# Reordering of the MoE routing hand-off: router products, top-2 selection, rank sums, the first token gather and the weight split around it

A Trainium2 kernel in raw Bass, reviewed for correctness before it was run.

## The reference

~~~python
import jax
import jax.numpy as jnp
from jax import lax
import numpy as np
D_MODEL = 1024
BATCH = 1
SEQ = 256
DEPTH = 2
GRID_W = 64
N_MIXERS = 2
NORM_EPS = 1e-6
ROPE_THETA = 10000.0
RET_HEADS = 4
RET_DK = 256
RET_DV = 512
RET_QK = RET_HEADS * RET_DK
RET_V = RET_HEADS * RET_DV
RET_CHUNK = 128
ATT_HEADS = 8
ATT_KV_HEADS = 2
ATT_HD = 128
ATT_GROUP = ATT_HEADS // ATT_KV_HEADS
ATT_Q = ATT_HEADS * ATT_HD
ATT_KV = ATT_KV_HEADS * ATT_HD
Q_BLOCK = 128
D_FF = 2816
N_EXPERTS = 8
TOP_K = 2
D_FF_EXPERT = 3584
kernel_name = 'hybrid_retention_gqa_moe_adaln_encoder'
def rmsnorm(x, g):
    x32 = x.astype(jnp.float32)
    y = x32 * lax.rsqrt(jnp.mean(x32 * x32, axis=-1, keepdims=True) + NORM_EPS)
    return y.astype(x.dtype) * g
def modulate(h, shift, scale):
    return h * (1 + scale[:, None, :]) + shift[:, None, :]
def rope_1d(x, pos):
    d = x.shape[-1]
    freqs = ROPE_THETA ** (-jnp.arange(0, d // 2, dtype=jnp.float32) * 2.0 / d)
    ang = pos[:, None] * freqs[None, :]
    cos = jnp.cos(ang)[None, :, None, :].astype(x.dtype)
    sin = jnp.sin(ang)[None, :, None, :].astype(x.dtype)
    x1, x2 = jnp.split(x, 2, axis=-1)
    return jnp.concatenate([x1 * cos - x2 * sin, x1 * sin + x2 * cos], axis=-1)
def axial_rope(x, row, col):
    half = x.shape[-1] // 2
    return jnp.concatenate([rope_1d(x[..., :half], row), rope_1d(x[..., half:], col)], axis=-1)
def grid_positions(seq_len):
    rows = seq_len // GRID_W
    row = jnp.repeat(jnp.arange(rows, dtype=jnp.float32), GRID_W)
    col = jnp.tile(jnp.arange(GRID_W, dtype=jnp.float32), rows)
    return row, col
def chunk_retention(q, k, v, gamma, include_diag):
    bsz, seq, heads, dk = q.shape
    dv = v.shape[-1]
    n = seq // RET_CHUNK
    log_g = jnp.log(gamma)
    idx = jnp.arange(RET_CHUNK, dtype=jnp.float32)
    diff = idx[:, None] - idx[None, :]
    mask = diff >= 0 if include_diag else diff > 0
    d_intra = jnp.where(mask[None], jnp.exp(jnp.maximum(diff, 0.0)[None] * log_g[:, None, None]), 0.0).astype(q.dtype)
    xi = jnp.exp((idx[:, None] + 1.0) * log_g[None, :]).astype(q.dtype)
    zeta = jnp.exp((RET_CHUNK - 1.0 - idx[:, None]) * log_g[None, :]).astype(q.dtype)
    chunk_decay = jnp.exp(RET_CHUNK * log_g).astype(q.dtype)
    qc = q.reshape(bsz, n, RET_CHUNK, heads, dk)
    kc = k.reshape(bsz, n, RET_CHUNK, heads, dk)
    vc = v.reshape(bsz, n, RET_CHUNK, heads, dv)
    scores = jnp.einsum('bnihd,bnjhd->bnhij', qc, kc) * d_intra[None, None]
    y_intra = jnp.einsum('bnhij,bnjhe->bnihe', scores, vc)
    def step(state, inp):
        q_i, k_i, v_i = inp
        y_cross = jnp.einsum('bihd,bhde->bihe', q_i, state) * xi[None, :, :, None]
        state = state * chunk_decay[None, :, None, None] + jnp.einsum('bjhd,bjhe->bhde', k_i * zeta[None, :, :, None], v_i)
        return state, y_cross
    xs = (jnp.moveaxis(qc, 1, 0), jnp.moveaxis(kc, 1, 0), jnp.moveaxis(vc, 1, 0))
    state0 = jnp.zeros((bsz, heads, dk, dv), q.dtype)
    _, y_cross = lax.scan(step, state0, xs)
    y = y_intra + jnp.moveaxis(y_cross, 0, 1)
    return y.reshape(bsz, seq, heads, dv)
def retention_mixer(h, w_in, decay_logit, gn_g, w_out, row, col):
    bsz, seq, _ = h.shape
    proj = h @ w_in
    q, k, v, g = jnp.split(proj, [RET_QK, 2 * RET_QK, 2 * RET_QK + RET_V], axis=-1)
    q = axial_rope(q.reshape(bsz, seq, RET_HEADS, RET_DK), row, col)
    k = axial_rope(k.reshape(bsz, seq, RET_HEADS, RET_DK), row, col) * (RET_DK ** -0.5)
    v = v.reshape(bsz, seq, RET_HEADS, RET_DV)
    gamma = jax.nn.sigmoid(decay_logit.astype(jnp.float32))
    fwd = chunk_retention(q, k, v, gamma[0], True)
    bwd = jnp.flip(chunk_retention(jnp.flip(q, 1), jnp.flip(k, 1), jnp.flip(v, 1), gamma[1], False), 1)
    y = (fwd + bwd).astype(jnp.float32)
    mu = jnp.mean(y, axis=-1, keepdims=True)
    var = jnp.mean(jnp.square(y - mu), axis=-1, keepdims=True)
    y = ((y - mu) * lax.rsqrt(var + NORM_EPS)).reshape(bsz, seq, RET_V).astype(h.dtype) * gn_g
    return (jax.nn.silu(g) * y) @ w_out
def gqa_mixer(h, w_qkv, q_norm_g, k_norm_g, w_out, row, col):
    bsz, seq, _ = h.shape
    proj = h @ w_qkv
    q, k, v = jnp.split(proj, [ATT_Q, ATT_Q + ATT_KV], axis=-1)
    q = axial_rope(rmsnorm(q.reshape(bsz, seq, ATT_HEADS, ATT_HD), q_norm_g), row, col)
    k = axial_rope(rmsnorm(k.reshape(bsz, seq, ATT_KV_HEADS, ATT_HD), k_norm_g), row, col)
    v = v.reshape(bsz, seq, ATT_KV_HEADS, ATT_HD)
    nb = seq // Q_BLOCK
    qb = q.reshape(bsz, nb, Q_BLOCK, ATT_KV_HEADS, ATT_GROUP, ATT_HD).transpose(1, 0, 2, 3, 4, 5)
    scale = ATT_HD ** -0.5
    def block(q_blk):
        s = jnp.einsum('bqkgd,bskd->bkgqs', q_blk, k).astype(jnp.float32) * scale
        p = jax.nn.softmax(s, axis=-1).astype(v.dtype)
        return jnp.einsum('bkgqs,bskd->bqkgd', p, v)
    o = lax.map(block, qb)
    o = o.transpose(1, 0, 2, 3, 4, 5).reshape(bsz, seq, ATT_Q)
    return o @ w_out
def swiglu(h, w_gate, w_up, w_down):
    return (jax.nn.silu(h @ w_gate) * (h @ w_up)) @ w_down
def moe_swiglu(h, w_router, b_router, w_gate, w_up, w_down):
    logits = (h @ w_router).astype(jnp.float32) + b_router.astype(jnp.float32)
    top_v, top_i = lax.top_k(logits, TOP_K)
    top_w = jax.nn.softmax(top_v, axis=-1)
    combine = jnp.sum(jax.nn.one_hot(top_i, N_EXPERTS, dtype=jnp.float32) * top_w[..., None], axis=-2).astype(h.dtype)
    out = jnp.zeros_like(h)
    for e in range(N_EXPERTS):
        out = out + combine[..., e:e + 1] * swiglu(h, w_gate[e], w_up[e], w_down[e])
    return out
def setup_inputs(seed: int = 0) -> dict:
    key = jax.random.key(seed)
    ks = iter(jax.random.split(key, 40))
    D = D_MODEL
    def nrm(shape, scale):
        return jax.random.normal(next(ks), shape, jnp.float32) * scale
    def gain(n):
        return 1.0 + nrm((n,), 0.02)
    a = 5.0 + jnp.arange(RET_HEADS, dtype=jnp.float32)
    base_logit = jnp.log(2.0 ** a - 1.0)
    inp = {}
    inp['x'] = nrm((BATCH, SEQ, D), 1.0)
    inp['c'] = nrm((BATCH, D), 1.0)
    inp['l0_ada_w'] = nrm((D, 6 * D), 0.5 * D ** -0.5)
    inp['l0_ada_b'] = nrm((6 * D,), 0.01)
    inp['l0_norm1_g'] = gain(D)
    inp['l0_norm2_g'] = gain(D)
    inp['l0_ret_w_in'] = nrm((D, 2 * RET_QK + 2 * RET_V), D ** -0.5)
    inp['l0_ret_decay_logit'] = base_logit[None, :] + nrm((2, RET_HEADS), 0.01)
    inp['l0_ret_gn_g'] = gain(RET_V)
    inp['l0_ret_w_out'] = nrm((RET_V, D), RET_V ** -0.5)
    inp['l0_ffn_w_gate'] = nrm((D, D_FF), D ** -0.5)
    inp['l0_ffn_w_up'] = nrm((D, D_FF), D ** -0.5)
    inp['l0_ffn_w_down'] = nrm((D_FF, D), D_FF ** -0.5)
    inp['l1_ada_w'] = nrm((D, 6 * D), 0.5 * D ** -0.5)
    inp['l1_ada_b'] = nrm((6 * D,), 0.01)
    inp['l1_norm1_g'] = gain(D)
    inp['l1_norm2_g'] = gain(D)
    inp['l1_attn_w_qkv'] = nrm((D, ATT_Q + 2 * ATT_KV), D ** -0.5)
    inp['l1_attn_q_norm_g'] = gain(ATT_HD)
    inp['l1_attn_k_norm_g'] = gain(ATT_HD)
    inp['l1_attn_w_out'] = nrm((ATT_Q, D), ATT_Q ** -0.5)
    inp['l1_moe_w_router'] = nrm((D, N_EXPERTS), D ** -0.5)
    inp['l1_moe_b_router'] = nrm((N_EXPERTS,), 0.01)
    inp['l1_moe_w_gate'] = nrm((N_EXPERTS, D, D_FF_EXPERT), D ** -0.5)
    inp['l1_moe_w_up'] = nrm((N_EXPERTS, D, D_FF_EXPERT), D ** -0.5)
    inp['l1_moe_w_down'] = nrm((N_EXPERTS, D_FF_EXPERT, D), D_FF_EXPERT ** -0.5)
    inp['final_ada_w'] = nrm((D, 2 * D), 0.5 * D ** -0.5)
    inp['final_ada_b'] = nrm((2 * D,), 0.01)
    inp['final_norm_g'] = gain(D)
    return inp
def reference(x, c, l0_ada_w, l0_ada_b, l0_norm1_g, l0_norm2_g, l0_ret_w_in, l0_ret_decay_logit, l0_ret_gn_g, l0_ret_w_out, l0_ffn_w_gate, l0_ffn_w_up, l0_ffn_w_down, l1_ada_w, l1_ada_b, l1_norm1_g, l1_norm2_g, l1_attn_w_qkv, l1_attn_q_norm_g, l1_attn_k_norm_g, l1_attn_w_out, l1_moe_w_router, l1_moe_b_router, l1_moe_w_gate, l1_moe_w_up, l1_moe_w_down, final_ada_w, final_ada_b, final_norm_g):
    seq = x.shape[1]
    row, col = grid_positions(seq)
    c_act = jax.nn.silu(c)
    layers = [
        (l0_ada_w, l0_ada_b, l0_norm1_g, l0_norm2_g,
         (l0_ret_w_in, l0_ret_decay_logit, l0_ret_gn_g, l0_ret_w_out),
         (l0_ffn_w_gate, l0_ffn_w_up, l0_ffn_w_down)),
        (l1_ada_w, l1_ada_b, l1_norm1_g, l1_norm2_g,
         (l1_attn_w_qkv, l1_attn_q_norm_g, l1_attn_k_norm_g, l1_attn_w_out),
         (l1_moe_w_router, l1_moe_b_router, l1_moe_w_gate, l1_moe_w_up, l1_moe_w_down)),
    ]
    for i in range(DEPTH):
        ada_w, ada_b, n1, n2, mix_p, ffn_p = layers[i]
        mod = c_act @ ada_w + ada_b
        sh1, sc1, g1, sh2, sc2, g2 = jnp.split(mod, 6, axis=-1)
        h = modulate(rmsnorm(x, n1), sh1, sc1)
        if i % N_MIXERS == 0:
            m = retention_mixer(h, *mix_p, row, col)
        else:
            m = gqa_mixer(h, *mix_p, row, col)
        x = x + g1[:, None, :] * m
        h = modulate(rmsnorm(x, n2), sh2, sc2)
        if i % 2 == 0:
            f = swiglu(h, *ffn_p)
        else:
            f = moe_swiglu(h, *ffn_p)
        x = x + g2[:, None, :] * f
    fmod = c_act @ final_ada_w + final_ada_b
    fsh, fsc = jnp.split(fmod, 2, axis=-1)
    return modulate(rmsnorm(x, final_norm_g), fsh, fsc)
_drawn_inputs = setup_inputs
def setup_inputs(seed=0):
    import zlib
    import numpy as np
    out = dict(_drawn_inputs(seed))
    spreads = {}
    factors = {'l0_ada_b': 3.97,
     'l0_norm1_g': 5.802,
     'l0_norm2_g': 5.995,
     'l0_ret_gn_g': 6.686,
     'l1_ada_b': 4.733,
     'l1_norm1_g': 8.0,
     'l1_norm2_g': 18.632,
     'l1_attn_q_norm_g': 8.0,
     'l1_attn_k_norm_g': 8.0,
     'l1_moe_b_router': 29.209,
     'final_ada_b': 4.39,
     'final_norm_g': 7.756}
    for name, (base, spread) in spreads.items():
        noise = np.random.default_rng([zlib.crc32(name.encode()), seed]).standard_normal(out[name].shape)
        drawn = base * np.exp(spread * noise) if base else spread * noise
        out[name] = jnp.asarray(drawn.astype(out[name].dtype))
    for name, factor in factors.items():
        out[name] = (out[name] * factor).astype(out[name].dtype)
    return out
~~~

## The kernel before

This version passed the check below.

Parts that the change does not touch are left out, as marked.

~~~python
from contextlib import ExitStack
import numpy as np
import concourse.bass as bass
from concourse import mybir
P = 128
D = 1024
SEQ = 256
TT = SEQ // P
KT = D // P
GRID_W = 64
RH, RDK, RDV = 4, 256, 512
RQK, RV = RH * RDK, RH * RDV
W_IN = 2 * RQK + 2 * RV
AH, AKV, AHD = 8, 2, 128
QKV = (AH + 2 * AKV) * AHD
FF = 2816
E = 8
FE = 3584
EPS = 1e-6
ROPE_THETA = 10000.0
F32 = mybir.dt.float32
F32R = mybir.dt.float32r
I32 = mybir.dt.int32
U32 = mybir.dt.uint32
ALU = mybir.AluOpType
ACT = mybir.ActivationFunctionType
AX = mybir.AxisListType
UW = 2048
RING = 6
HRING = 3
CB = 512
U_RET = 0
N_IN = W_IN // CB
U_ROUT = U_RET + 2 * N_IN
FCH = 256
N_FF = FF // FCH
OUT_ORDER = ((0, 0), (0, 1), (0, 2), (1, 0), (1, 1), (1, 2), (0, 3), (1, 3))
U_FF = U_ROUT + 2 * (RV // CB)
U_QKV = U_FF + 3 * N_FF
QKV_ORDER = (2, 0, 1)
AQ_BANK = (7, 3, 2, 3, 2)
O_BANK = (7, 3, 7, 3, 7, 3, 7, 4)
QKV_BANK = ((0, 1), (2, 4), (0, 1))
U_AOUT = U_QKV + 2 * (QKV // CB)
U_MOE = U_AOUT + 2 * (D // CB)
ECH = 512
N_EC = FE // ECH
UNITS_ITEM = 6 * N_EC
U_END = U_MOE + E * UNITS_ITEM
SLOTS = 128
NOWHERE = 4096
N_TAB = 16
AC = 512
AK = KT // 2
A_IN = 8
A_FIN = A_IN
A_L1 = A_FIN + 4
A_FF = A_L1
A_AT = A_FF + N_FF - 1
A_END = A_AT + 2
HALF = D // 2
C_ID = 0
C_ONE = C_ID + P
C_EPS = C_ONE + P
C_TRI = C_EPS + 8
C_IOTA = C_TRI + P
C_RC = C_IOTA + P
C_RS = C_RC + TT * 2 * 64
C_AC = C_RS + TT * 2 * 64
C_AS = C_AC + TT * 2 * 32
C_N = C_AS + TT * 2 * 32
# ... lines 72 to 98 left out
def encoder(nc, x, l0_ada_w, l0_ada_b, l0_norm2_g, l0_ret_w_in, l0_ret_decay_logit,
# ... lines 100 to 104 left out
    with ctx:
# ... lines 106 to 114 left out
        def sem(name):
            return ctx.enter_context(nc.semaphore(name))
# ... lines 117 to 155 left out
        R = top[0]
        KW = 256
# ... lines 158 to 239 left out
        bank = ctx.enter_context(nc.psum_tensor("bank", [P, 8, 512], F32))
        fin_dram = nc.dram_tensor("fin_rows", [1, 2 * D], F32, kind="Internal").ap()
        h_dram = nc.dram_tensor("h_rows", [SEQ, D], F32, kind="Internal").ap()
        y_dram = nc.dram_tensor("y_rows", [2 * SEQ, D], F32, kind="Internal").ap()
# ... lines 244 to 407 left out
        COL_BANK = (4, 3)
# ... lines 409 to 415 left out
        def _(sp):
# ... lines 417 to 440 left out
            def load_ada(c, half, w, bias, col, more=0):
                sp.wait_ge(a_free[half], c + 1 + more)
                sp.dma_start(ada_w[:, half], rows(w)[:, AK * half:AK * half + AK, bass.ds(col, AC)]).then_inc(a_load[half], 16)
                if half == 0:
                    sp.dma_start(ada_b[0:1, :], bias.unsqueeze(0)[:, bass.ds(col, AC)]).then_inc(a_load[half], 16)
            def load_pre(half, k):
                src = rows(l0_ada_w)[:, k, 0:2 * D].rearrange("p (s n) -> p s n", s=2)
# ... lines 448 to 555 left out
        def _(pool):
# ... lines 557 to 604 left out
            for n, tab in ((1, ktab), (0, qtab)):
                gain = again[:, n, :].rearrange("p (f s i) -> p f s i", f=2, s=2)
                for i, c0 in enumerate((C_AC, C_AS)):
                    for t in range(TT):
                        trig = cst[:, c0 + t * 64:c0 + (t + 1) * 64].rearrange("p (f i) -> p f i", f=2)
                        nc.gpsimd.tensor_tensor(tab[:, i, t, :].rearrange("p (f s i) -> p f s i", f=2, s=2), gain,
                                                trig.unsqueeze(2).to_broadcast([P, 2, 2, 32]), ALU.mult).then_inc(tab_done, 1)
            pool.wait_ge(tr_done, 12)
            pool.dma_start(normg[:, :], l1_norm2_g.partition_broadcast(P)).then_inc(g_in, 16)
# ... lines 614 to 617 left out
            pool.dma_start(normg[:, :], final_norm_g.partition_broadcast(P)).then_inc(g_in, 16)
            pool.wait_ge(r_mm, 1)
            nc.gpsimd.memset(moe[:, :, :], 0.0).then_inc(m_zero, 1)
            yv = y_dram.rearrange("(r t p) d -> r p t d", r=2, p=P)
            pool.wait_ge(m_zero, 1)
            for r in range(2):
                pool.dma_start(yv[r], moe[:, :, :]).then_inc(y_zero, 16)
            pool.wait_ge(hrow_out, 32)
            pool.wait_ge(r_meta, 1)
            passes = pool.value_load(meta[0:1, 2 * N_TAB:2 * N_TAB + 1], min_val=E, max_val=E + 3)
# ... lines 628 to 669 left out
        def _(act):
# ... lines 671 to 700 left out
            def high_T(s, tiles=(0, 1)):
                for i in range(2 * tiles[0], 2 * tiles[-1] + 2):
                    act.wait_ge(tr_done, 4 * s + i + 1)
                    t, g = i // 2, i % 2
                    nc.scalar.copy(hT_hi[:, 4 * g:4 * g + 4, t * P:(t + 1) * P],
                                   bank[:, 4 + i, :].rearrange("p (k n) -> p k n", k=4)).then_inc(hT_hi_done, 1)
            act.wait_ge(c_in, 16)
            nc.scalar.activation(cact[:, :], vecs[:, 0, :], ACT.Silu).then_inc(c_act, 1)
# ... lines 709 to 731 left out
            PAIRS = [(0, 1), (2, 4), (5, 6)]
# ... lines 733 to 869 left out
            with act.Fori(1, (N_FF - 1) // 2) as it:
                f_chunk(it, 0, True)
                f_chunk(it, 1, True)
            high(U_QKV - 1)
            ada_high(A_AT - 2)
# ... lines 875 to 948 left out
            for h in range(AH):
# ... lines 950 to 958 left out
                if h == 4:
                    act.wait_ge(r_in, 32)
                    nc.scalar.copy(wr_hl[:, :, 0:E], wr[:, :, :]).then_inc(r_w, 1)
                if h == AH - 2:
                    high_o(3)
            nc.scalar.activation(warm[:, 3:4], eps, ACT.Sqrt)
            o_take(AH - 1)
            def copy_rows(t):
                act.wait_ge(h_ready, 2 * 3 + t + 1)
                act.dma_start(h_dram[t * P:(t + 1) * P, :], hs[:, t, :]).then_inc(hrow_out, 16)
                nc.scalar.copy(hh[:, t, :], hs[:, t, :]).then_inc(hh_done, 1)
            def high_e(b, more=0, occ=0):
                act.wait_ge(w_load[b % RING], 32 * (b // RING + 1) + occ * 32)
                nc.scalar.copy(hi_e(b), stage[:, b % RING, :]).then_inc(hi_done, 1)
            high_e(U_MOE)
            norm(3, (10, 12), (0,))
            copy_rows(0)
            high_T(3, (0,))
            norm(3, (10, 12), (1,))
            high_T(3, (1,))
            copy_rows(1)
            act.wait_ge(w_used, RING + U_AOUT + 4)
            high_e(U_MOE + 1)
            high_e(U_MOE + 2)
            act.wait_ge(r_d, 1)
            nc.scalar.activation(rsm[:, :, 5, 0:1], rsm[:, :, 4, 0:1], ACT.Exp).then_inc(r_e, 1)
            high_e(U_MOE + 3)
            act.wait_ge(hl_done, 2)
            act.wait_ge(hrow_out, 32)
            high_e(U_MOE + 4)
            def take_gathered(w):
                act.wait_ge(gath, w * 2 + 1)
                nc.scalar.copy(hg_hi[:, :, :], bank[:, 6:8, :].rearrange("p b (k n) -> p (b k) n", k=4)).then_inc(hg_hi_done, 1)
            def take_rows(w):
                act.wait_ge(g_tr, w + 1)
                act.wait_ge(w_used, w * UNITS_ITEM + (RING + U_MOE - 4))
                nc.scalar.copy(hg_hi[:, :, :], bank[:, 6:8, :].rearrange("p b (k n) -> p (b k) n", k=4)).then_inc(hg_hi_done, 1)
            def take_index(w, first=False):
                act.wait_ge(put_tr, w + 1)
                if first:
                    nc.scalar.copy(ix[:, 0:24], bank[:, 3, 0:24]).then_inc(put_done, 1)
                else:
                    act.wait_ge(gidx_done, w)
                    act.wait_ge(snext_done, w * 2)
                    nc.scalar.copy(ix[:, 0:9], bank[:, 3, 0:9]).then_inc(put_done, 1)
            def e_silu_step(n, used):
                act.wait_ge(w_used, used)
                act.wait_ge(e_act, n)
# ... lines 1007 to 1011 left out
                act.wait_ge(dn_w, n + 1)
                cols = slice(n * CB, (n + 1) * CB)
                nc.scalar.copy(dn_hi[:, cols], dnw[n][:, :]).then_inc(dn_hi_done, 1)
            def take_out(w, used):
                act.wait_ge(w_used, used)
                act.wait_ge(y_sent, w)
                nc.scalar.copy(yout[:, :], bank[:, 4:6, :].rearrange("p b n -> p (b n)")).then_inc(dn_out, 1)
            def chunk(b, n, more, occ):
                for k in range(4):
                    high_e(b + k, more, occ)
                e_high_act(n - 1)
                high_e(b + 4, more, occ)
                high_e(b + 5, more, occ)
                e_silu_step(n, more + (RING + b + 2))
            def middle(w, first=2):
                with act.Fori(first, N_EC - 1) as j:
                    chunk(U_MOE + 4, w * N_EC + j, w * UNITS_ITEM + j * 6 - 6, w * N_EC + j - 1)
            take_gathered(0)
            act.wait_ge(hg_hi_done, 1)
            act.wait_ge(gath, 2)
            high_e(U_MOE + 5)
            e_silu_step(0, RING + U_MOE + 2)
            for k in range(2, 4):
                high_e(U_MOE + 4 + k)
            e_high_act(0)
            take_index(0, True)
            high_e(U_MOE + 8)
            high_e(U_MOE + 9)
            e_silu_step(1, RING + U_MOE + 6)
            for j in range(2, N_EC - 1):
                chunk(U_MOE - 2 + 6 * j, j, 0, 0)
                if j > 3:
                    ada_take(A_AT + j - 4, mod_at((A_AT + j - 4 - A_L1) * AC))
            passes = act.value_load(meta[0:1, 2 * N_TAB:2 * N_TAB + 1], min_val=E, max_val=E + 3)
            with act.Fori(1, passes) as w:
                m, o = w * UNITS_ITEM, w * N_EC
                chunk(U_MOE - 8, o - 1, m, o)
                b = U_MOE - 2
                high_e(b, m, o)
                high_e(b + 1, m, o)
                take_rows(w)
                high_e(b + 2, m, o)
                high_e(b + 3, m, o)
                e_high_act(o - 1)
                high_e(b + 4, m, o)
                high_e(b + 5, m, o)
                e_silu_step(o, m + (RING + b + 2))
                b = U_MOE + 4
                for k in range(4):
                    high_e(b + k, m, o)
                take_out(w, m + (RING + U_MOE + 4))
                e_high_act(o)
                high_e(b + 4, m, o)
                high_e(b + 5, m, o)
                e_silu_step(o + 1, m + (RING + b + 2))
                take_index(w)
# ... lines 1068 to 1070 left out
            chunk(U_END - 8, o + (E * N_EC - 1), m, o)
            high_e(U_END - 2, m, o)
            high_e(U_END - 1, m, o)
            act.wait_ge(put_tr, extra + (E + 1))
            nc.scalar.copy(ix[:, 30:31], bank[:, 3, SEQ:SEQ + 1])
# ... lines 1076 to 1087 left out
        def _(dve):
# ... lines 1089 to 1101 left out
            def ada(c, half, more=0, split=None):
# ... lines 1103 to 1106 left out
                for j in range(AK):
# ... lines 1108 to 1113 left out
                    else:
                        ins.then_inc(a_acc, 1)
                        dve.wait_ge(a_acc, c + 1 + more)
                    if split is not None and j == 1:
                        ada_low(split, more)
                dve.sem_inc(a_free[half], 1)
# ... lines 1120 to 1143 left out
            def low_T(s, tiles=(0, 1)):
                for i in range(2 * tiles[0], 2 * tiles[-1] + 2):
                    dve.wait_ge(hT_hi_done, 4 * s + i + 1)
                    t, g = i // 2, i % 2
                    nc.vector.tensor_tensor(hT_lo[:, 4 * g:4 * g + 4, t * P:(t + 1) * P],
                                            bank[:, 4 + i, :].rearrange("p (k n) -> p k n", k=4),
                                            hT_hi[:, 4 * g:4 * g + 4, t * P:(t + 1) * P].bitcast(F32),
                                            ALU.subtract).then_inc(hT_done, 1)
            def residual(s, order, used):
                m = mods[:, s % 2, 2]
                for (n, t, src), u in zip(order, used):
                    cols = slice(n * CB, (n + 1) * CB)
                    if u is None:
                        dve.wait_ge(t0_done, s + 1)
                    else:
# ... lines 1159 to 1352 left out
            def f_mul(cc):
                dve.wait_ge(f_silu, cc + 1)
                dve.wait_ge(f_tr, cc)
                nc.vector.tensor_tensor(fact[:, :, :], bank[:, 0:2, FCH:2 * FCH], fsil[:, :, :], ALU.mult).then_inc(f_act, 1)
            def f_low_act(cc, dst=faT_lo, part=faT_hi):
                dve.wait_ge(f_hi, cc + 1)
                nc.vector.tensor_tensor(dst[:, :, :], bank[:, 2, :].rearrange("p (k n) -> p k n", k=2),
                                        part[:, :, :].bitcast(F32), ALU.subtract).then_inc(f_lo, 1)
            def f_units(it, q, between=None):
                b = U_FF + 2 + 3 * q
# ... lines 1363 to 1436 left out
            def head_rope(first, m, tab, ready):
# ... lines 1438 to 1440 left out
                xh = x.rearrange("p t (h d) -> p t h d", h=m)
                part = slice(first // 2 % 2 * 2 * AHD, (first // 2 % 2 * 2 + m) * AHD)
                c, sn = apc[:, :, part], aps[:, :, part]
                for z, j in ((c, 0), (sn, 1)):
                    ins = nc.vector.tensor_tensor(z.rearrange("p t (h d) -> p t h d", h=m), xh,
                                                  tab[:, j, :, :].unsqueeze(2).to_broadcast([P, TT, m, AHD]), ALU.mult)
                link(ins)
                x, c, sn = (z.rearrange("p t (g s i) -> p t g s i", s=2, i=32) for z in (x, c, sn))
                nc.vector.tensor_tensor(x[:, :, :, 0, :], c[:, :, :, 0, :], sn[:, :, :, 1, :], ALU.subtract)
                return nc.vector.tensor_tensor(x[:, :, :, 1, :], c[:, :, :, 1, :], sn[:, :, :, 0, :], ALU.add)
            def head_scales(i):
                dve.wait_ge(hroot, i + 1)
# ... lines 1453 to 1471 left out
            kx = qkv[:, :, AH * AHD:(AH + AKV) * AHD].rearrange("p t (h d) -> p t h d", h=AKV)
            nc.vector.tensor_tensor(kx, kx, ahs[:, :, 2, AH:AH + AKV].unsqueeze(3).to_broadcast([P, TT, AKV, AHD]),
                                    ALU.mult).then_inc(arope, 1)
            low(U_QKV + 5)
# ... lines 1476 to 1522 left out
            dve.wait_ge(r_w, 1)
            nc.vector.tensor_tensor(wr_hl[:, :, E:2 * E], wr[:, :, :], wr_hl[:, :, 0:E].bitcast(F32), ALU.subtract).then_inc(r_w, 1)
            low_o(3)
            o_low(6)
# ... lines 1527 to 1537 left out
            def norm_tile(s, t, after):
# ... lines 1539 to 1544 left out
                nc.vector.scalar_tensor_tensor(out=hs[:, t, :], in0=hs[:, t, :], scalar=rstd[:, t:t + 1],
                                               in1=m[:, 0, :], op0=ALU.mult, op1=ALU.add).then_inc(h_ready, 1)
            def rows_low(t):
                dve.wait_ge(hh_done, t + 1)
                nc.vector.tensor_tensor(hl[:, t, :], hs[:, t, :], hh[:, t, :].bitcast(F32), ALU.subtract).then_inc(hl_done, 1)
            def low_e(b, more=0):
                dve.wait_ge(hi_done, b + 1 + more)
                nc.vector.tensor_tensor(lo[:, b % RING, :], stage[:, b % RING, :], hi_e(b).bitcast(F32),
                                        ALU.subtract).then_inc(lo_done, 1)
            low_e(U_MOE)
            for t in range(TT):
                residual_tile(t)
                norm_tile(3, t, 10 + 2 * t)
            low_T(3)
            rows_low(0)
            io8 = iota[:, 0:8]
            dve.wait_ge(r_mm, 1)
            both = rsm[:, :, 0, :]
            link(nc.vector.tensor_tensor(both, bank[:, 0:2, 0:E], brt[:, :].unsqueeze(1).to_broadcast([P, TT, E]), ALU.add))
            link(nc.vector.tensor_tensor(both, bank[:, 0:2, E:2 * E], both, ALU.add))
            for step in range(4):
                for t in range(TT):
                    r = rsm[:, t]
                    if step == 0:
                        ins = nc.vector.max(r[:, 1, :], r[:, 0, :])
                    if step == 1:
                        ins = nc.vector.max_index(ridx[:, t, :], r[:, 1, :], r[:, 0, :])
                    if step == 2:
                        ins = nc.vector.tensor_copy(r[:, 2, :], ridx[:, t, :])
                    if step == 3:
                        nc.vector.tensor_scalar(r[:, 6, :], io8, r[:, 2, 0:1], None, ALU.is_equal)
                        ins = nc.vector.tensor_scalar(r[:, 7, :], io8, r[:, 2, 1:2], None, ALU.is_equal)
                link(ins)
            nc.vector.tensor_tensor(rsm[:, :, 8, :], rsm[:, :, 6, :], rsm[:, :, 7, :], ALU.add).then_inc(r_sel, 1)
            nc.vector.tensor_tensor(rsm[:, :, 4, 0:1], rsm[:, :, 1, 1:2], rsm[:, :, 1, 0:1], ALU.subtract).then_inc(r_d, 1)
            rows_low(1)
            dve.wait_ge(r_rank, 1)
            dve.wait_ge(r_sel, 1)
            ranks = bank[:, 2, 0:16].rearrange("p (t e) -> p t e", t=TT)
            link(nc.vector.scalar_tensor_tensor(out=rsm[:, :, 3, :], in0=ranks, scalar=1000.0,
                                                in1=rsm[:, :, 8, :], op0=ALU.add, op1=ALU.mult))
            link(nc.vector.tensor_scalar(pos[:, :, 0:E], rsm[:, :, 3, :], -1000.0, None, ALU.add))
            nc.vector.tensor_scalar(pos[:, :, E:2 * E], rsm[:, :, 3, :], -1000.0 - SLOTS, None, ALU.add)
            for t in range(TT):
                ins = nc.vector.tensor_scalar(pick[:, t, :], iota, pos[:, t, 0:1], None, ALU.is_equal)
            ins.then_inc(pick_done, 1)
            def choose(tile, col):
                for t in range(TT):
                    ins = nc.vector.tensor_scalar(tile[:, t, :], iota, pos[:, t, col], None, ALU.is_equal)
                return ins
            def low_gathered(w):
                dve.wait_ge(gath, w * 2 + 2)
                nc.vector.tensor_copy(hg_lo[:, :, :], bank[:, 4:6, :].rearrange("p b (k n) -> p (b k) n", k=4)).then_inc(hg_lo_done, 1)
            def e_mul(n, used):
                dve.wait_ge(w_used, used)
                dve.wait_ge(e_silu, n + 1)
                nc.vector.tensor_tensor(eact[:, :], bank[:, 1, :], esil[:, :], ALU.mult).then_inc(e_act, 1)
            def low_rows(w):
                dve.wait_ge(hg_hi_done, w + 1)
                nc.vector.tensor_tensor(hg_lo[:, :, :], bank[:, 6:8, :].rearrange("p b (k n) -> p (b k) n", k=4),
                                        hg_hi[:, :, :].bitcast(F32), ALU.subtract).then_inc(hg_lo_done, 1)
            def e_low_act(n, dst=eaT_lo, part=eaT_hi):
                dve.wait_ge(e_hi, n + 1)
                nc.vector.tensor_tensor(dst[:, :, :], bank[:, 2, :].rearrange("p (k n) -> p k n", k=4),
                                        part[:, :, :].bitcast(F32), ALU.subtract).then_inc(e_lo, 1)
            low_e(U_MOE + 1)
            low_gathered(0)
            low_e(U_MOE + 2)
            low_e(U_MOE + 3)
            q0 = slice(0, 1)
            link(nc.vector.tensor_scalar(rflag[q0, 0, :], bank[q0, 2, 16:24], float(SLOTS), None, ALU.is_gt))
            link(nc.vector.tensor_scalar(rflag[q0, 1, :], cst[q0, C_IOTA:C_IOTA + 8], -1.0, float(N_TAB), ALU.mult, ALU.add))
            link(nc.vector.tensor_tensor(rflag[q0, 2, :], rflag[q0, 0, :], rflag[q0, 1, :], ALU.mult))
            link(nc.vector.max(rflag[q0, 3, :], rflag[q0, 2, :]))
            link(nc.vector.tensor_copy(rtab[q0, 0:E], cst[q0, C_IOTA:C_IOTA + E]))
            link(nc.vector.tensor_copy(rtab[q0, N_TAB:N_TAB + E], cst[q0, C_IOTA:C_IOTA + E]))
            link(nc.vector.tensor_scalar(rtab[q0, E:N_TAB], rflag[q0, 3, :], -1.0, float(N_TAB), ALU.mult, ALU.add))
            link(nc.vector.tensor_scalar(rtab[q0, E:N_TAB], rtab[q0, E:N_TAB], float(E - 1), None, ALU.min))
            link(nc.vector.tensor_scalar(rtab[q0, N_TAB + E:2 * N_TAB], rtab[q0, E:N_TAB], float(E), None, ALU.add))
            link(nc.vector.tensor_reduce(rtab[q0, 2 * N_TAB + 1:2 * N_TAB + 2], rflag[q0, 0, :], AX.X, ALU.add))
            link(nc.vector.tensor_scalar(rtab[q0, 2 * N_TAB:2 * N_TAB + 1], rtab[q0, 2 * N_TAB + 1:2 * N_TAB + 2], float(E), None, ALU.add))
            nc.vector.tensor_copy(meta[q0, 0:2 * N_TAB + 2], rtab[q0, 0:2 * N_TAB + 2]).then_inc(r_meta, 1)
            def weigh_down(n):
                dve.wait_ge(dn_part, n + 1)
                cols = slice(n * CB, (n + 1) * CB)
                nc.vector.scalar_tensor_tensor(out=dnw[n][:, :], in0=bank[:, 4 + n, :], scalar=ix[:, 30:31],
                                               in1=mods[:, 1, 2, cols], op0=ALU.mult, op1=ALU.mult).then_inc(dn_w, 1)
            def low_down(n):
                dve.wait_ge(dn_hi_done, n + 1)
# ... lines 1634 to 1648 left out
            for t in range(TT):
                nc.vector.tensor_copy(tokv[:, t, 8:9], cst[:, C_EPS + 1 + t:C_EPS + 2 + t])
                ins = nc.vector.tensor_scalar(tokv[:, t, 0:E], rsm[:, t, 7, :], float(SEQ), cst[:, C_EPS + 3 + t:C_EPS + 4 + t],
                                              ALU.mult, ALU.add)
            ins.then_inc(tokv_done, 1)
# ... lines 1654 to 1659 left out
            for t in range(TT):
                r = rsm[:, t]
                link(nc.vector.tensor_scalar(r[:, 5, 1:2], r[:, 5, 0:1], 1.0, None, ALU.add))
                link(nc.vector.reciprocal(r[:, 5, 2:3], r[:, 5, 1:2]))
# ... lines 1664 to 1749 left out
        def _(pe):
            mm = nc.tensor.matmul
            def ada_sum(c, more=0):
                pe.wait_ge(a_acc, c + 1 + more)
                pe.wait_ge(a_out, c + 1 + more)
                mm(bank[:, 3, :], ones, ada_acc[:, c % 2, :], start=True, stop=True).then_inc(a_sum, 1)
            def ada_split_sum(c, more=0):
                pe.wait_ge(a_lo, split_count(c, more))
                pe.wait_ge(a_out, c + 1 + more)
                mm(bank[:, 3, :], ones_r[:, :], high_sum(c, more), start=True, stop=False)
                mm(bank[:, 3, :], ones_r[:, :], ada_lo[:, c % 2, :], start=False, stop=True).then_inc(a_sum, 1)
            def keep_busy(n, b):
                for _ in range(n):
                    mm(bank[:, b, 0:P], ones, ident, start=True, stop=True)
            def turn(s, tiles=(0, 1), halves=None):
                for i in range(2 * tiles[0], 2 * tiles[-1] + 2):
                    t, g = i // 2, i % 2
# ... lines 1767 to 1831 left out
            PAIRS = [(0, 1), (2, 4), (5, 6)]
# ... lines 1833 to 1875 left out
            OUT = [(0, 1), (6, 7)]
# ... lines 1877 to 1951 left out
            for t in range(TT):
                for j in range(2):
# ... lines 1954 to 1956 left out
                    for k in range(4):
                        if t == 0 and j == 1 and k == 3:
                            turn(1, (1,), 0)
                        ins = three(bank[:, t, :], hT_hi[:, 4 * j + k, tok], hT_lo[:, 4 * j + k, tok], h[:, k, :], l[:, k, :],
                                    j == 0 and k == 0, j == 1 and k == 3)
                    if t:
# ... lines 1963 to 1970 left out
            ada_sum(A_FIN + 3)
            f_down(U_FF + 4, 0, 0, True, False)
            f_turn(1)
            f_chunk(U_FF + 5, 0, 2, False, A_FF)
# ... lines 1975 to 1980 left out
            ada_split_sum(A_AT - 2)
            f_down(U_QKV - 1, 0, N_FF - 1, False, True, lhs=(faT2_hi, faT2_lo))
            def qkv_unit(k):
                i, kg = k // 2, k % 2
                product(U_QKV + k, 0, 4, 4 * kg, hT_hi, hT_lo, [bank[:, QKV_BANK[i][t], :] for t in range(TT)],
                        kg == 0, kg == 1)
            def qkv_half(k, t, between=None):
                i, kg = k // 2, k % 2
                h, l = unit(U_QKV + k, 4)
                tok = slice(t * P, (t + 1) * P)
                for j in range(4):
                    if j == 3 and between is not None:
                        between()
                    ins = three(bank[:, QKV_BANK[i][t], :], hT_hi[:, 4 * kg + j, tok], hT_lo[:, 4 * kg + j, tok],
                                h[:, j, :], l[:, j, :], kg == 0 and j == 0, kg == 1 and j == 3)
                if t == TT - 1:
# ... lines 1997 to 2005 left out
            def a_scores(h):
                if h >= 2:
                    pe.wait_ge(at_exp, 2 * h - 2)
                for t in range(TT):
                    ins = mm(bank[:, 4 + h % 2, t * SEQ:(t + 1) * SEQ], aqT[:, h, t * P:(t + 1) * P],
                             akT[:, h // (AH // AKV), :], start=True, stop=True)
                ins.then_inc(at_sc, 1)
            def a_turn(h):
# ... lines 2014 to 2021 left out
            def a_values(h):
# ... lines 2023 to 2026 left out
                for k in range(TT):
                    ins = mm(bank[:, O_BANK[h], 0:SEQ], qkv[:, k, vo:vo + AHD], probT[:, h % 2, k, :],
                             start=(k == 0), stop=(k == TT - 1))
                ins.then_inc(at_o, 1)
            def ao_unit(k, t):
# ... lines 2032 to 2034 left out
                l = lo[:, (U_AOUT + k) % RING, :].rearrange("p (k n) -> p k n", k=4)
                tok = slice(t * P, (t + 1) * P)
                for j in range(4):
                    ins = three(bank[:, 2 * n + t, :], oT_hi[:, 4 * kg + j, tok], oT_lo[:, 4 * kg + j, tok],
                                h[:, j, :], l[:, j, :], kg == 0 and j == 0, kg == 1 and j == 3)
                if t == TT - 1:
                    ins.then_inc(w_used, 1)
                elif kg == 1:
                    ins.then_inc(ao_done, 1)
            turn(2, (0,), 2)
            for t in range(TT):
                for k in range(2):
                    pe.wait_ge(hT_done, 4 * 2 + 2 * t + k + 1)
                    qkv_half(k, t, (lambda: turn(2, (1,), 2)) if t == 0 and k == 1 else None)
            qkv_unit(2)
            qkv_unit(3)
# ... lines 2051 to 2073 left out
                    aq_turn(2 + h)
                if h:
                    a_values(h - 1)
                if h == 5:
                    pe.wait_ge(o_lo, 4)
                    ao_unit(0, 0)
                if h == 6:
                    ao_unit(0, 1)
                    pe.wait_ge(aq_out, 5)
                if h == 7:
                    ao_unit(1, 0)
            a_values(AH - 1)
            ao_unit(1, 1)
            pe.wait_ge(o_lo, AH)
            for t in range(TT):
                ao_unit(2, t)
                ao_unit(3, t)
            pe.wait_ge(r_w, 2)
            for t in range(TT):
                turn(3, (t,))
                if t == 0:
                    keep_busy(16, 2)
            for t in range(TT):
                pe.wait_ge(hT_done, 4 * 3 + 2 * t + 2)
                tok = slice(t * P, (t + 1) * P)
                for k in range(KT):
                    mm(bank[:, t, 0:2 * E], hT_hi[:, k, tok], wr_hl[:, k, :], start=(k == 0), stop=False)
                    ins = mm(bank[:, t, 0:2 * E], hT_lo[:, k, tok], wr_hl[:, k, :], start=False, stop=(k == KT - 1))
            ins.then_inc(r_mm, 1)
            keep_busy(6, 5)
            pe.wait_ge(r_sel, 1)
            mm(bank[:, 2, 0:8], tri, rsm[:, 0, 8, :], start=True, stop=True)
            mm(bank[:, 2, 8:16], tri, rsm[:, 1, 8, :], start=True, stop=False)
            mm(bank[:, 2, 8:16], ones, rsm[:, 0, 8, :], start=False, stop=True)
            mm(bank[:, 2, 16:24], ones, rsm[:, 0, 8, :], start=True, stop=False)
            mm(bank[:, 2, 16:24], ones, rsm[:, 1, 8, :], start=False, stop=True).then_inc(r_rank, 1)
            def gather(w):
                pe.wait_ge(pick_done, w + 1)
                for part, b0 in ((hh, 6), (hl, 4)):
                    for k in range(KT):
                        for t in range(TT):
                            ins = mm(bank[:, b0 + k // 4, (k % 4) * P:(k % 4 + 1) * P], part[:, t, k * P:(k + 1) * P],
                                     pick[:, t, :], start=(t == 0), stop=(t == TT - 1))
                    ins.then_inc(gath, 1)
            def unit_e(b, nk, more):
                pe.wait_ge(lo_done, b + 1 + more)
                h = hi_e(b).rearrange("p (k n) -> p k n", k=nk)
                l = lo[:, b % RING, :].rearrange("p (k n) -> p k n", k=nk)
                return h, l
            def index_rows(w):
                pe.wait_ge(pick_done, w + 2)
                for t in range(TT):
                    ins = mm(bank[:, 3, 0:9], pick_next[:, t, :].bitcast(F32), tokv[:, t, 0:9], start=(t == 0), stop=(t == TT - 1))
                ins.then_inc(put_tr, 1)
            def turn_pick(ready):
                pe.wait_ge(pick_done, ready)
                for t in range(TT):
                    nc.tensor.transpose(bank[:, 3, t * P:(t + 1) * P], pick[:, t, :].bitcast(F32), ident)
                for t in range(TT):
                    ins = mm(bank[:, 3, SEQ:SEQ + 1], pick[:, t, :].bitcast(F32), tokv[:, t, 9:10], start=(t == 0), stop=(t == TT - 1))
                ins.then_inc(put_tr, 1)
            def turn_rows(w):
# ... lines 2136 to 2144 left out
            def e_down_step(b, more, n, first, last, hi_a=eaT_hi, lo_a=eaT_lo, between=None):
                pe.wait_ge(e_lo, n + 1)
                for g in range(2):
# ... lines 2148 to 2153 left out
                    ins.then_inc(w_used, 1)
                    if g == 0 and between is not None:
                        e_turn(between)
            def e_down_last(b, more, n):
# ... lines 2158 to 2166 left out
            def scatter():
                pe.wait_ge(put_done, extra + (E + 1))
                for n in range(2):
                    pe.wait_ge(dn_done, n + 1)
                    cols = slice(n * CB, (n + 1) * CB)
                    for t in range(TT):
                        mm(bank[:, (6, 4)[t] + n, :], put[:, t * P:(t + 1) * P], dn_hi[:, cols], start=True, stop=False)
                        mm(bank[:, (6, 4)[t] + n, :], put[:, t * P:(t + 1) * P], dn_lo[:, cols], start=False, stop=True).then_inc(scat, 1)
            def e_half(b, j, more):
                for g in range(2):
# ... lines 2177 to 2181 left out
            def first_half():
                h, l = unit_e(U_MOE, 4, 0)
                for k in range(4):
                    mm(bank[:, 0, :], hg_hi[:, k, :], h[:, k, :], start=(k == 0), stop=False)
                    mm(bank[:, 0, :], hg_hi[:, k, :], l[:, k, :], start=False, stop=False)
                pe.wait_ge(hg_lo_done, 1)
                for k in range(4):
                    ins = mm(bank[:, 0, :], hg_lo[:, k, :], h[:, k, :], start=False, stop=False)
                ins.then_inc(w_used, 1)
                h, l = unit_e(U_MOE + 1, 4, 0)
                for k in range(4):
                    ins = three(bank[:, 0, :], hg_hi[:, 4 + k, :], hg_lo[:, 4 + k, :], h[:, k, :], l[:, k, :], False, k == 3)
                ins.then_inc(w_used, 1)
            def e_gate_up(b, more, n):
                pe.wait_ge(e_act, n)
                e_half(b, 0, more)
                e_half(b, 1, more)
            def chunk(b, n, more):
                e_gate_up(b, more, n)
                e_down_step(b + 4, more, n - 1, False, False)
                e_turn(n)
            def middle(w):
                with pe.Fori(2, N_EC - 1) as j:
                    chunk(U_MOE + 4, w * N_EC + j, w * UNITS_ITEM + j * 6 - 6)
            pe.wait_ge(hl_done, 2)
            keep_busy(2, 5)
            gather(0)
            pe.wait_ge(hg_hi_done, 1)
            first_half()
            e_half(U_MOE, 1, 0)
            pe.wait_ge(tokv_done, 1)
            for t in range(TT):
                mm(bank[:, 3, 16:24], pick[:, t, :].bitcast(F32), tokv[:, t, 0:E], start=(t == 0), stop=(t == TT - 1))
            index_rows(0)
            e_turn(0)
            e_gate_up(U_MOE + 4, 0, 1)
            e_down_step(U_MOE + 8, 0, 0, True, False)
            e_turn(1)
            for j in range(2, N_EC - 1):
                b = U_MOE - 2 + 6 * j
                e_gate_up(b, 0, j)
                if j == 4:
                    pe.wait_ge(put_done, 1)
                    ada_sum(A_AT)
# ... lines 2226 to 2232 left out
            with pe.Fori(1, passes) as w:
# ... lines 2234 to 2238 left out
                e_gate_up(U_MOE - 2, m, o)
                e_down_step(U_MOE + 2, m, o - 1, False, True)
                e_turn(o)
                pe.wait_ge(e_act, o + 1)
# ... lines 2243 to 2246 left out
                pe.wait_ge(dn_out, w)
                e_down_step(U_MOE + 8, m, o, True, False)
                e_turn(o + 1)
                middle(w)
# ... lines 2251 to 2258 left out
_INS = ['x', 'c', 'l0_ada_w', 'l0_ada_b', 'l0_norm1_g', 'l0_norm2_g', 'l0_ret_w_in', 'l0_ret_decay_logit',
# ... lines 2260 to 2263 left out
def kernel(**inputs):
# ... lines 2265 to 2272 left out
    for name, a in given.items():
        arrays[f"in_{name}"] = a
        args.append(nc.dram_tensor(f"in_{name}", a.shape, mybir.dt.from_np(a.dtype), kind="ExternalInput").ap())
    out = nc.dram_tensor("out_0", (1, SEQ, D), F32, kind="ExternalOutput").ap()
    encoder(nc, *args, out)
    r = _run(nc, [arrays], core_ids=[0])
    return r.results[0]["out_0"]
~~~

## The change

The change shortens the critical path from the last norm to the first expert's gather. Router products over the high halves start before the low halves are ready. The top-2 one-hot work is batched over both token tiles, and the ranks are announced before the per-expert totals are summed. The second tile's low split and one weight split move behind the pick matrices, so that the tensor engine can start gathering the high rows sooner.

~~~diff
--- before.py
+++ after.py
@@ -982,11 +982,8 @@
             high_e(U_MOE + 2)
             act.wait_ge(r_d, 1)
             nc.scalar.activation(rsm[:, :, 5, 0:1], rsm[:, :, 4, 0:1], ACT.Exp).then_inc(r_e, 1)
             high_e(U_MOE + 3)
-            act.wait_ge(hl_done, 2)
-            act.wait_ge(hrow_out, 32)
-            high_e(U_MOE + 4)
             def take_gathered(w):
                 act.wait_ge(gath, w * 2 + 1)
                 nc.scalar.copy(hg_hi[:, :, :], bank[:, 6:8, :].rearrange("p b (k n) -> p (b k) n", k=4)).then_inc(hg_hi_done, 1)
             def take_rows(w):
@@ -1026,8 +1023,11 @@
             def middle(w, first=2):
                 with act.Fori(first, N_EC - 1) as j:
                     chunk(U_MOE + 4, w * N_EC + j, w * UNITS_ITEM + j * 6 - 6, w * N_EC + j - 1)
             take_gathered(0)
+            act.wait_ge(hl_done, 2)
+            act.wait_ge(hrow_out, 32)
+            high_e(U_MOE + 4)
             act.wait_ge(hg_hi_done, 1)
             act.wait_ge(gath, 2)
             high_e(U_MOE + 5)
             e_silu_step(0, RING + U_MOE + 2)
@@ -1561,34 +1561,34 @@
             dve.wait_ge(r_mm, 1)
             both = rsm[:, :, 0, :]
             link(nc.vector.tensor_tensor(both, bank[:, 0:2, 0:E], brt[:, :].unsqueeze(1).to_broadcast([P, TT, E]), ALU.add))
             link(nc.vector.tensor_tensor(both, bank[:, 0:2, E:2 * E], both, ALU.add))
-            for step in range(4):
+            for step in range(2):
                 for t in range(TT):
                     r = rsm[:, t]
                     if step == 0:
                         ins = nc.vector.max(r[:, 1, :], r[:, 0, :])
                     if step == 1:
                         ins = nc.vector.max_index(ridx[:, t, :], r[:, 1, :], r[:, 0, :])
-                    if step == 2:
-                        ins = nc.vector.tensor_copy(r[:, 2, :], ridx[:, t, :])
-                    if step == 3:
-                        nc.vector.tensor_scalar(r[:, 6, :], io8, r[:, 2, 0:1], None, ALU.is_equal)
-                        ins = nc.vector.tensor_scalar(r[:, 7, :], io8, r[:, 2, 1:2], None, ALU.is_equal)
                 link(ins)
+            link(nc.vector.tensor_copy(rsm[:, :, 2, :], ridx[:, :, :]))
+            for i in range(2):
+                ins = nc.vector.tensor_tensor(rsm[:, :, 6 + i, :], io8.unsqueeze(1).to_broadcast([P, TT, 8]),
+                                              rsm[:, :, 2, i:i + 1].to_broadcast([P, TT, 8]), ALU.is_equal)
+            link(ins)
             nc.vector.tensor_tensor(rsm[:, :, 8, :], rsm[:, :, 6, :], rsm[:, :, 7, :], ALU.add).then_inc(r_sel, 1)
             nc.vector.tensor_tensor(rsm[:, :, 4, 0:1], rsm[:, :, 1, 1:2], rsm[:, :, 1, 0:1], ALU.subtract).then_inc(r_d, 1)
-            rows_low(1)
             dve.wait_ge(r_rank, 1)
             dve.wait_ge(r_sel, 1)
             ranks = bank[:, 2, 0:16].rearrange("p (t e) -> p t e", t=TT)
             link(nc.vector.scalar_tensor_tensor(out=rsm[:, :, 3, :], in0=ranks, scalar=1000.0,
                                                 in1=rsm[:, :, 8, :], op0=ALU.add, op1=ALU.mult))
             link(nc.vector.tensor_scalar(pos[:, :, 0:E], rsm[:, :, 3, :], -1000.0, None, ALU.add))
-            nc.vector.tensor_scalar(pos[:, :, E:2 * E], rsm[:, :, 3, :], -1000.0 - SLOTS, None, ALU.add)
             for t in range(TT):
                 ins = nc.vector.tensor_scalar(pick[:, t, :], iota, pos[:, t, 0:1], None, ALU.is_equal)
             ins.then_inc(pick_done, 1)
+            rows_low(1)
+            nc.vector.tensor_scalar(pos[:, :, E:2 * E], rsm[:, :, 3, :], -1000.0 - SLOTS, None, ALU.add)
             def choose(tile, col):
                 for t in range(TT):
                     ins = nc.vector.tensor_scalar(tile[:, t, :], iota, pos[:, t, col], None, ALU.is_equal)
                 return ins
@@ -1611,8 +1611,9 @@
             low_gathered(0)
             low_e(U_MOE + 2)
             low_e(U_MOE + 3)
             q0 = slice(0, 1)
+            dve.wait_ge(r_rank, 2)
             link(nc.vector.tensor_scalar(rflag[q0, 0, :], bank[q0, 2, 16:24], float(SLOTS), None, ALU.is_gt))
             link(nc.vector.tensor_scalar(rflag[q0, 1, :], cst[q0, C_IOTA:C_IOTA + 8], -1.0, float(N_TAB), ALU.mult, ALU.add))
             link(nc.vector.tensor_tensor(rflag[q0, 2, :], rflag[q0, 0, :], rflag[q0, 1, :], ALU.mult))
             link(nc.vector.max(rflag[q0, 3, :], rflag[q0, 2, :]))
@@ -2088,29 +2089,37 @@
             for t in range(TT):
                 ao_unit(2, t)
                 ao_unit(3, t)
             pe.wait_ge(r_w, 2)
-            for t in range(TT):
-                turn(3, (t,))
-                if t == 0:
-                    keep_busy(16, 2)
-            for t in range(TT):
+            def route_high(t):
+                pe.wait_ge(hT_hi_done, 4 * 3 + 2 * t + 2)
+                for k in range(KT):
+                    mm(bank[:, t, 0:2 * E], hT_hi[:, k, t * P:(t + 1) * P], wr_hl[:, k, :], start=(k == 0), stop=False)
+            def route_low(t):
                 pe.wait_ge(hT_done, 4 * 3 + 2 * t + 2)
-                tok = slice(t * P, (t + 1) * P)
                 for k in range(KT):
-                    mm(bank[:, t, 0:2 * E], hT_hi[:, k, tok], wr_hl[:, k, :], start=(k == 0), stop=False)
-                    ins = mm(bank[:, t, 0:2 * E], hT_lo[:, k, tok], wr_hl[:, k, :], start=False, stop=(k == KT - 1))
-            ins.then_inc(r_mm, 1)
-            keep_busy(6, 5)
+                    ins = mm(bank[:, t, 0:2 * E], hT_lo[:, k, t * P:(t + 1) * P], wr_hl[:, k, :], start=False, stop=(k == KT - 1))
+                return ins
+            turn(3, (0,))
+            keep_busy(4, 2)
+            route_high(0)
+            keep_busy(9, 2)
+            turn(3, (1,))
+            route_low(0)
+            route_high(1)
+            route_low(1).then_inc(r_mm, 1)
+            keep_busy(9, 5)
             pe.wait_ge(r_sel, 1)
             mm(bank[:, 2, 0:8], tri, rsm[:, 0, 8, :], start=True, stop=True)
             mm(bank[:, 2, 8:16], tri, rsm[:, 1, 8, :], start=True, stop=False)
-            mm(bank[:, 2, 8:16], ones, rsm[:, 0, 8, :], start=False, stop=True)
+            mm(bank[:, 2, 8:16], ones, rsm[:, 0, 8, :], start=False, stop=True).then_inc(r_rank, 1)
             mm(bank[:, 2, 16:24], ones, rsm[:, 0, 8, :], start=True, stop=False)
             mm(bank[:, 2, 16:24], ones, rsm[:, 1, 8, :], start=False, stop=True).then_inc(r_rank, 1)
             def gather(w):
                 pe.wait_ge(pick_done, w + 1)
                 for part, b0 in ((hh, 6), (hl, 4)):
+                    if part is hl:
+                        pe.wait_ge(hl_done, 2)
                     for k in range(KT):
                         for t in range(TT):
                             ins = mm(bank[:, b0 + k // 4, (k % 4) * P:(k % 4 + 1) * P], part[:, t, k * P:(k + 1) * P],
                                      pick[:, t, :], start=(t == 0), stop=(t == TT - 1))
@@ -2202,10 +2211,9 @@
                 e_turn(n)
             def middle(w):
                 with pe.Fori(2, N_EC - 1) as j:
                     chunk(U_MOE + 4, w * N_EC + j, w * UNITS_ITEM + j * 6 - 6)
-            pe.wait_ge(hl_done, 2)
-            keep_busy(2, 5)
+            keep_busy(4, 5)
             gather(0)
             pe.wait_ge(hg_hi_done, 1)
             first_half()
             e_half(U_MOE, 1, 0)
~~~

## The check

The check is the build for the chip, then a run in the instruction-level simulator with its race detector on. The run must end, and the outputs must be finite and agree with the reference within bounds. The ways it can end:

A. it passes
B. a data race: two accesses to the same memory (SBUF, PSUM or DRAM) that nothing orders, a PSUM bank conflict among them
C. a semaphore race: a wait that different increments can meet, or an increment or clear that is not ordered with a wait and can change what the wait sees
D. deadlock or hang: instructions wait on each other for ever, whether the build finds the cycle, the simulator stops, or the run times out
E. NaN or inf turns up in an output or on the way
F. wrong values: finite, but they differ from the reference by more than the check allows
G. a read of memory that was never written or still holds another tile's data, or an access out of bounds
H. the build refuses the kernel: no space, an operand or instruction that the hardware rules do not allow, or a check of the builder such as low-precision accumulation
I. the chip stops the program with an error

## The review, before the run

**Router products.** `route_high(t)` waits `hT_hi_done` for 14 and 16, and `route_low(t)` waits `hT_done` for the same values. These match four increments per norm with s = 3. Bank 0 is opened only after `turn(3, (0,))` and bank 1 only after `turn(3, (1,))`, so the residual reads of those banks should precede (the body of `turn` is not shown). The interleaved work goes to bank 2 and banks 6 and 7, so neither group's written bits are cleared. `keep_busy(9, 5)` follows `hT_done` 16, so bank 5 is free. Safe.

**Top-2 batch.** `ridx` to `rsm[:, :, 2, :]` is a linked copy. Both `is_equal` operands broadcast to [P, 2, 8], and the second is linked before the sum. Values and shapes match the old per-tile code. Safe.

**`pos` upper half.** It is written later, but still by DVE before the linked `rflag` chain. The `choose` reads in the visible code are on DVE too. Safe.

**Scalar-engine move.** `high_e(U_MOE + 4)` keeps its waits on `hl_done` 2 and `hrow_out` 32, and `hi_done` still counts in unit order. `take_gathered(0)` needs `gath` 1. That needs only `pick_done`, which does not depend on U_MOE + 4. `hl_done` 2 needs `hh_done` 2, which the scalar engine supplied earlier. There is no cycle.

**Bank 2.** Previously the single `r_rank` increment sat on the last product. Now the first increment is on `mm(bank[:, 2, 8:16], ones, ...)`, and PE goes straight on to two products into `bank[:, 2, 16:24]`. DVE passes `dve.wait_ge(r_rank, 1)` and reads `ranks = bank[:, 2, 0:16]`.

The columns are disjoint and the start flag clears bits only, so the numbers survive. It is still a PE write and a DVE read of one bank in all four quadrants. The new `dve.wait_ge(r_rank, 2)` comes after that read and protects only the `rflag` read. Nothing makes PE wait for DVE. The Trainium skill's PSUM page says disjoint columns of one bank and quadrant still collide. The two accesses are close in time, because PE issues the next products immediately.

**`hh`, second tile.** The old `pe.wait_ge(hl_done, 2)` before `gather(0)` also covered `hh`, because `rows_low(t)` waits `hh_done` t + 1. The wait now stands only under `if part is hl`. The `hh` half starts on `pick_done` 1 alone.

Before `pick_done`, DVE runs only `rows_low(0)`, so it has seen `hh_done` 1. `rows_low(1)` now follows the increment. The scalar engine writes `hh[:, 1, :]` in `copy_rows(1)`, which comes after `high_T(3, (1,))`. The `hT_hi_done` 16 that PE and DVE observe therefore does not cover it.

The other links into the pick (`r_mm`, `r_rank`, `r_sel`) come from PE and DVE. No path leads from the copy of `hh[:, 1, :]` to PE's read of the same bytes at `part[:, t, ...]` with t = 1. `hh[:, 0, :]` is covered through `rows_low(0)`. The `hl` half is covered by its own wait.

In practice the copy probably finishes long before the pick, so stale data or NaN is unlikely. A detector that follows semaphores would still report it.

**Semaphore counts.** `r_rank` gets two ordered increments from one engine, with waits at 1 and then 2. `gath`, `hl_done`, `hh_done` and `pick_done` totals are unchanged. No semaphore race is visible.

**Numerics.** Only the accumulation order of the router sums changes, by rounding.

The least trusted place is the early hand-off to the gather. The `r_rank` split exposes bank 2, and the narrowed `hl_done` wait exposes `hh[:, 1, :]`. Both are unordered accesses.

A 9%, B 83%, C 2%, D 1%, E 1%, F 1%, G 1%, H 1%, I 1%.

Forecast: B

## The result

The version failed with a data race.

~~~text
PsumBankConflict: PSUM bank conflict (core 0): DVE READ(bank) and the earlier PE WRITE(bank) both use PSUM bank 2, partitions 0-31, and nothing orders them: the earlier instruction is PE instruction #2236 and engine DVE is only synchronized with PE instructions through #2234. Two engines may not access one 2048-byte PSUM bank within the same 32-partition quadrant at the same time, reads included and whether or not their bytes overlap (here partitions 0-127 on PE and 0-127 on DVE): the bank is one single-ported RAM per partition and the hardware does not arbitrate. On trn2 the NEFF runs to completion and NRT reports TRAINIUM_NC_ERROR_TYPE_PSUM_COLLISION (NRT_EXEC_COMPLETED_WITH_ERR, code 1004), a colliding read can return corrupted data and a colliding Activation or DVE write is mostly dropped; measured for every pairing of a PE write, an Activation read or write and a DVE read or write in one block, clean across quadrants and across banks. Order the two with a semaphore wait, or put them on different banks. (neuron-cc's scheduler fences such pairs, in a pass concourse does not run; Tile serializes the accesses to each PSUM bank.)
Prior Instruction I-6214 :  PE Matmult out=[dt.float32@bank_set+1040:[[4096, 128], [1, 8]]] in=[dt.float32@rsm_155_set+144:[[160, 128], [1, 8]], dt.float32@cst_67_set+128:[[1288, 128], [1, 128]]] start_tensor_calc=False stop_tensor_calc=True tile_size=(128, 128) tile_position=(0, 0)  update:S[r_rank]++1
Current Instruction I-3413 : DVE TensorScalarPtr wait:S[r_sel]>=1 out=[dt.float32@rsm_155_set+24:[[160, 128], [80, 2], [1, 8]]] in=[dt.float32@bank_set+1024:[[4096, 128], [1, 16]], 1000, dt.float32@rsm_155_set+64:[[160, 128], [80, 2], [1, 8]]] op0=AluOpType.add reverse0=False op1=AluOpType.mult reverse1=False apply_transpose=False is_tensor_scalar_addr=False is_scalar_tensor_tensor=True is_tensor_tensor_scan=False negate_second_output=False  update:S[v_link]++1
~~~

## The repair

A later version passed the same check. Against the failing version:

~~~diff
--- before.py
+++ after.py
@@ -1607,19 +1607,19 @@
                 dve.wait_ge(e_hi, n + 1)
                 nc.vector.tensor_tensor(dst[:, :, :], bank[:, 2, :].rearrange("p (k n) -> p k n", k=4),
                                         part[:, :, :].bitcast(F32), ALU.subtract).then_inc(e_lo, 1)
             low_e(U_MOE + 1)
             low_gathered(0)
             low_e(U_MOE + 2)
             low_e(U_MOE + 3)
             q0 = slice(0, 1)
             dve.wait_ge(r_rank, 2)
-            link(nc.vector.tensor_scalar(rflag[q0, 0, :], bank[q0, 2, 16:24], float(SLOTS), None, ALU.is_gt))
+            link(nc.vector.tensor_scalar(rflag[q0, 0, :], bank[q0, 3, 24:32], float(SLOTS), None, ALU.is_gt))
             link(nc.vector.tensor_scalar(rflag[q0, 1, :], cst[q0, C_IOTA:C_IOTA + 8], -1.0, float(N_TAB), ALU.mult, ALU.add))
             link(nc.vector.tensor_tensor(rflag[q0, 2, :], rflag[q0, 0, :], rflag[q0, 1, :], ALU.mult))
             link(nc.vector.max(rflag[q0, 3, :], rflag[q0, 2, :]))
             link(nc.vector.tensor_copy(rtab[q0, 0:E], cst[q0, C_IOTA:C_IOTA + E]))
             link(nc.vector.tensor_copy(rtab[q0, N_TAB:N_TAB + E], cst[q0, C_IOTA:C_IOTA + E]))
             link(nc.vector.tensor_scalar(rtab[q0, E:N_TAB], rflag[q0, 3, :], -1.0, float(N_TAB), ALU.mult, ALU.add))
             link(nc.vector.tensor_scalar(rtab[q0, E:N_TAB], rtab[q0, E:N_TAB], float(E - 1), None, ALU.min))
             link(nc.vector.tensor_scalar(rtab[q0, N_TAB + E:2 * N_TAB], rtab[q0, E:N_TAB], float(E), None, ALU.add))
             link(nc.vector.tensor_reduce(rtab[q0, 2 * N_TAB + 1:2 * N_TAB + 2], rflag[q0, 0, :], AX.X, ALU.add))
@@ -2106,22 +2106,23 @@
             turn(3, (1,))
             route_low(0)
             route_high(1)
             route_low(1).then_inc(r_mm, 1)
             keep_busy(9, 5)
             pe.wait_ge(r_sel, 1)
             mm(bank[:, 2, 0:8], tri, rsm[:, 0, 8, :], start=True, stop=True)
             mm(bank[:, 2, 8:16], tri, rsm[:, 1, 8, :], start=True, stop=False)
             mm(bank[:, 2, 8:16], ones, rsm[:, 0, 8, :], start=False, stop=True).then_inc(r_rank, 1)
-            mm(bank[:, 2, 16:24], ones, rsm[:, 0, 8, :], start=True, stop=False)
-            mm(bank[:, 2, 16:24], ones, rsm[:, 1, 8, :], start=False, stop=True).then_inc(r_rank, 1)
+            mm(bank[:, 3, 24:32], ones, rsm[:, 0, 8, :], start=True, stop=False)
+            mm(bank[:, 3, 24:32], ones, rsm[:, 1, 8, :], start=False, stop=True).then_inc(r_rank, 1)
             def gather(w):
                 pe.wait_ge(pick_done, w + 1)
+                pe.wait_ge(hh_done, 2)
                 for part, b0 in ((hh, 6), (hl, 4)):
                     if part is hl:
                         pe.wait_ge(hl_done, 2)
                     for k in range(KT):
                         for t in range(TT):
                             ins = mm(bank[:, b0 + k // 4, (k % 4) * P:(k % 4 + 1) * P], part[:, t, k * P:(k + 1) * P],
                                      pick[:, t, :], start=(t == 0), stop=(t == TT - 1))
                     ins.then_inc(gath, 1)
             def unit_e(b, nk, more):
~~~

## Which parts matter

Each of these was run through the same check:

- only the part of the repair at lines 1616 to 1616 (from `link(nc.vector.tensor_scalar(rflag[q0, 0, :], bank[q0, 2, 16:24], floa`) of the failing version: failed with a data race, as before
- only the part of the repair at lines 2115 to 2119 (from `mm(bank[:, 2, 16:24], ones, rsm[:, 0, 8, :], start=True, stop=False)`) of the failing version: passed the check

## Why

**The fault.** Before the change, the only `r_rank` increment sat on the last of the rank and totals products into bank 2. A DVE wait for 1 therefore covered every write of the rank and total sums. The change put a first increment on the rank product and left the totals in the same bank:

`mm(bank[:, 2, 8:16], ones, rsm[:, 0, 8, :], start=False, stop=True).then_inc(r_rank, 1)`
`mm(bank[:, 2, 16:24], ones, rsm[:, 0, 8, :], start=True, stop=False)`
`mm(bank[:, 2, 16:24], ones, rsm[:, 1, 8, :], start=False, stop=True).then_inc(r_rank, 1)`

DVE runs `dve.wait_ge(r_rank, 1)` and then reads `bank[:, 2, 0:16]` as `ranks`. PE waits for nothing between the first increment and the two totals products. The added `dve.wait_ge(r_rank, 2)` stands after the rank read, so it orders the later `rflag` read and not the rank read.

**How the message follows.** The DVE operand `bank_set+1024` with 16 elements is bank 2, columns 0 to 15, since 2 × 512 = 1024. The PE output `bank_set+1040` is bank 2, column 16. Its input `rsm_155_set+144` is tile 1, row 8 (80 + 64). It also updates `r_rank`, so PE #2236 is the second totals product.

Counting back, #2235 is the first totals product and #2234 is the rank product with the first increment. DVE is synchronized "through #2234", which is exactly what a wait for 1 buys. The columns differ, but bank and partitions are the same.

**The repair.** The totals move to `bank[:, 3, 24:32]`, so no PE write to bank 2 directly follows the first increment. This is a cure, because the two accesses now use different banks. The new bank 3 read is ordered by `r_rank` 2. PE's next shown write to bank 3 waits for `tokv_done`, which DVE raises after the `rflag` chain.

**What the part runs decide.** The part at lines 2115 to 2119 passes alone. It holds the bank move and also the inserted `pe.wait_ge(hh_done, 2)`, so the runs do not separate the two. The message itself is explained by the bank move; the added PE wait cannot order a bank 2 read by DVE.

From the code shown, `hh[:, 1, :]` had lost its cover. The old `hl_done` wait stood before the whole gather, and now stands only before the `hl` half. `rows_low(1)`, which waits `hh_done` 2, moved behind `pick_done`. That looks like a second race which the first stop hid. Whether the bank move alone would then stop on it is not run.

Line 1616 alone fails as before, because PE still writes bank 2. It does not touch the race, but it is needed for the meaning of the repair, since it reads the totals at their new place. Without it, `rflag` reads columns 16 to 23 of bank 2. By the shown lines these still hold the `keep_busy` product, presumably ones, so no expert is flagged above `SLOTS`. The pass without it suggests that the checked inputs overflow no expert. An input that does would lose its extra passes (not run).

Delaying the rank read until `r_rank` is 2 should also order bank 2, at the cost of the early hand-off (not run).

## On a chip

Yes, it can do harm: the Trainium skill's PSUM page says a TensorE write and a VectorE read of one bank and quadrant at the same time raise `PSUM_COLLISION` (status 1004) and can return wrong data, even at disjoint columns. PE issues the totals products with no wait after the increment that releases DVE, so an overlap is plausible, but no chip run of this kernel is shown. For `hh`, the chip would read old bytes only if the scalar copy were late, which nothing shown measures.

## The review in hindsight

The review was right, and the deciding step was to ask what PE does after the first `r_rank` increment. It set `bank[:, 2, 0:16]` against the two products into `bank[:, 2, 16:24]` and saw that "Nothing makes PE wait for DVE". It did not let the disjoint columns or the new wait for 2 close the question. The tool named that read and the second of those two products.

Its second finding, the lost cover of `hh[:, 1, :]`, agrees with the `hh_done` wait in the repair. No run isolates that race, so its flat statement that both are unordered accesses rests, for `hh`, on reading the code shown.

## What to carry to other kernels

When a semaphore increment moves earlier in a run of matmuls, list every later write of that engine to the same PSUM bank up to a wait that the reader's completion releases. Disjoint columns do not separate a PE write from a DVE read, so consider another bank for the later products, and check what else reads and writes that bank, or keep the wait on the last of them. When a wait is moved or narrowed, write down every buffer it covered indirectly and find what orders each one now. When a result moves to another place, move its readers too, because a passing run may not exercise them.
